# A change to a kernel

A Trainium2 kernel in raw Bass. Each change is traced through the code before it is run; then its result is given, and at the end why.

## The inputs

From the reference program:

~~~python
D_MODEL = 1024
BATCH = 1
SEQ = 512
DEPTH = 2
HEAD_DIM = 64
MIX_WIDTH = D_MODEL
A_HEADS = 4
DIFF_QK_DIM = HEAD_DIM // 2
DIFF_V_DIM = HEAD_DIM
B_HEADS = 6
C_HEADS = 6
DILATED_PATTERNS = ((128, 1), (512, 4), (2048, 16))
Q_BLOCK = 128
ROPE_THETA = 10000.0
D_FF = 2816
CONV_WIDTH = 3
NORM_EPS = 1e-6
SUBLN_EPS = 1e-5
FORGET_BIAS_INIT = 4.0
A_Q = A_HEADS * 2 * DIFF_QK_DIM
A_K = A_HEADS * 2 * DIFF_QK_DIM
A_V = A_HEADS * DIFF_V_DIM
B_W = B_HEADS * HEAD_DIM
C_W = C_HEADS * HEAD_DIM
IN_COLS = A_Q + A_K + A_V + 3 * B_W + 3 * C_W + C_HEADS
DEPTH_2 = 1
CHUNK = 64
N_MEM = 256
D_MIX = D_MODEL
D_RNN = D_MIX // 2
D_ATT = D_MIX - D_RNN
N_RNN_BLOCKS = 8
RNN_BLOCK = D_RNN // N_RNN_BLOCKS
CONV_WIDTH_2 = 4
RG_LRU_C = 8.0
N_ATT_HEADS = 8
ATT_HEAD_DIM = D_ATT // N_ATT_HEADS
LEFT_CHUNKS = 8
BAND = (LEFT_CHUNKS + 1) * CHUNK
REL_CLIP = 128
N_XHEADS = 4
XHEAD_DIM = D_MODEL // N_XHEADS
N_GROUPS = 4
EXPERTS_PER_GROUP = 8
N_EXPERTS = N_GROUPS * EXPERTS_PER_GROUP
def setup_inputs(seed=0):
    out = dict(first_inputs(seed))
    for name, value in second_inputs(seed + 1).items():
        if name != "x":
            out[name + "_2"] = value
    return out
def setup_inputs(seed=0):
    import zlib
    import numpy as np
    out = dict(_drawn_inputs(seed))
    spreads = {}
    factors = {'g_attn': 3.802,
     'subln_g': 3.404,
     'g_mlp': 3.593,
     'conv_b': 3.867,
     'rnn_ba_2': 8.0,
     'rnn_bx_2': 4.858,
     'gn_att_w_2': 3.18,
     'ln2_w_2': 8.0,
     'mem_norm_w_2': 8.0,
     'router_group_b_2': 64.0,
     'router_expert_b_2': 38.352,
     'final_norm_w_2': 7.772,
     'ln3_w_2': 8.0}
    for name, (base, spread) in spreads.items():
        noise = np.random.default_rng([zlib.crc32(name.encode()), seed]).standard_normal(out[name].shape)
        drawn = base * np.exp(spread * noise) if base else spread * noise
        out[name] = jnp.asarray(drawn.astype(out[name].dtype))
    for name, factor in factors.items():
        out[name] = (out[name] * factor).astype(out[name].dtype)
    return out
~~~

## The kernel

This version passes the check below. Parts that the changes do not touch are left out, as marked.

~~~python
import math
from contextlib import ExitStack
import numpy as np
import concourse.bass as bass
from concourse import mybir
P = 128
T = 512
NT = T // P
D = 1024
KD = D // P
DEPTH = 2
HD = 64
A_HEADS, B_HEADS, C_HEADS = 4, 6, 6
HEADS = A_HEADS + B_HEADS + C_HEADS
PAIRS = HEADS // 2
D_FF = 2816
FT = D_FF // P
FH = FT // 2
IN_COLS = 3 * D + C_HEADS
QUARTER = 256
RING = 5
NEG = -1.0e30
NORM_EPS, SUBLN_EPS, EPS2 = 1e-6, 1e-5, 1e-6
D_RNN = 512
CT = D_RNN // P
W_CONV2 = 4
HEADS2 = 8
XHEADS, XDIM = 4, 256
NMEM = 256
GROUPS, PER_GROUP = 4, 8
EXPERTS = GROUPS * PER_GROUP
D_EXP = 512
NR = GROUPS + EXPERTS
BLK = 128
BLOCKS = 40
ROWS = BLOCKS * BLK
IN_SLOTS, OUT_SLOTS, UP_SLOTS, DOWN_SLOTS = 12, 4, FH, (FH + 1) // 2
SLOTS = IN_SLOTS + OUT_SLOTS + 2 * (UP_SLOTS + DOWN_SLOTS)
assert SLOTS == 50 and SLOTS % RING == 0
HALVES = [2] * (IN_SLOTS + OUT_SLOTS) + ([2] * (UP_SLOTS + DOWN_SLOTS - 1) + [0]) * 2
CUM = [sum(HALVES[:i]) for i in range(SLOTS + 1)]
TILES = CUM[SLOTS]
IN2, OUT2 = 10, 4
SLOTS2 = IN2 + OUT2 + 16
MOD_CHUNKS = 6 * D // QUARTER
MOD_FIRST = 2 * D // QUARTER
MOD_PAIRS = (MOD_CHUNKS - MOD_FIRST) // 2
NEXT_PAIRS = MOD_FIRST // 2
QK_OF = {**{a: a for a in range(4)}, **{a: a - 2 for a in range(6, 12)}, **{a: a - 5 for a in range(15, 21)}}
V_OF = {4: 0, 5: 1, 12: 2, 13: 3, 14: 4, 21: 5, 22: 6, 23: 7}
ROPE = [0, 1, 2, 3, 6, 7, 8, 9, 10, 11]
QT = {"A": 0, "B": 4, "C": 10}
KT = {"A": 2, "B": 7, "C": 13}
C_GA, C_GM, C_CW, C_CB, C_SUB, C_LAM, C_MOD = 0, KD, 2 * KD, 2 * KD + 3 * FT, 2 * KD + 4 * FT, 105, 128
NPRM = 2 * KD + 4 * FT + 1
NCOL = C_MOD + 6 * KD
# ... lines 57 to 59 left out
K_CA, K_SA, K_CB, K_SB, K_MA, K_MB = (i * T for i in range(6))
K_ID, K_ON, K_OD, K_OR, K_BO, K_RA, K_RB, K_TRI = (6 * T + P * i for i in range(8))
K_SEL = K_TRI + P
K_TOK = K_SEL + C_HEADS * P
K_EI = K_TOK + NT
K_BB = K_EI + EXPERTS
NK = K_BB + BLOCKS
ATANH = [1 / 15, 1 / 13, 1 / 11, 1 / 9, 1 / 7, 1 / 5, 1 / 3]
N_LOGSIG = 14
ALU = mybir.AluOpType
ACT = mybir.ActivationFunctionType
AX = mybir.AxisListType
# ... lines 72 to 74 left out
def jobs_of_layer():
    out = []
    for kind, n, first in (("A", A_HEADS, 0), ("B", B_HEADS, A_HEADS), ("C", C_HEADS, A_HEADS + B_HEADS)):
        out += [(kind, h, first + h, qb) for h in range(n) for qb in range(NT)]
    return out
JOBS = jobs_of_layer()
MAPS = [2 if j[0] == "A" else 1 for j in JOBS]
UNIT0 = [sum(MAPS[:i]) for i in range(len(JOBS) + 1)]
UNITS = UNIT0[-1]
JOBS2 = [("D", h, h, qb) for h in range(HEADS2) for qb in range(NT)]
UNIT02 = list(range(len(JOBS2) + 1))
NS = 4
LAG = 3
CH_NORM, CH_ROPE, CH_MLP = 1, 2, 2
MLP_SLOTS = 2 * (UP_SLOTS + DOWN_SLOTS)
PIECE = KD * QUARTER // 2
CH_ATT = UNITS + sum(1 if m == 1 else 4 for m in MAPS)
CH_LAYER = 4 + 2 * CH_NORM + CH_ROPE * len(ROPE) + N_LOGSIG + CH_ATT + 2 + CH_MLP * FT
def build(nc, a):
    with ExitStack() as ctx:
        def sb(name, shape, dt=F32):
            return ctx.enter_context(nc.sbuf_tensor(name, shape, dt))
        def sem(name):
            return ctx.enter_context(nc.semaphore(name))
        shared = {"hT": [P, KD, T], "arena": [P, 26624], "S": [P, NS, T], "tmp": [P, 6 * T]}
        with ExitStack() as twins:
            hT_r, arena_r, S_r, tmp_r = [twins.enter_context(nc.sbuf_tensor(n + "_r", shape, F32R)) for n, shape in shared.items()]
        hT, arena, S, tmp = [sb(n, shape) for n, shape in shared.items()]
# ... lines 103 to 112 left out
        PT = arena[:, 22528:26624].rearrange("p (b k t) -> p b k t", b=2, k=NT)
        mod_w = arena[:, 22528:26624].rearrange("p (b k n) -> p b k n", b=2, k=KD)
        kc = sb("kc", [P, NK])
        ident, ones, onesD = kc[:, K_ID:K_ID + P], kc[:, K_ON:K_ON + P], kc[:, K_OD:K_OD + P]
        onesR, blk64 = kc[:, K_OR:K_OR + P], kc[:, K_BO:K_BO + P]
        toep = sb("toep", [P, 2, T])
        modacc = toep[:, :, :].rearrange("p a (b c) -> p (a b) c", c=QUARTER)
        sq = tmp[:, 0:2 * T].rearrange("p (b t) -> p b t", b=2)
        hn = tmp[:, 2 * T:4 * T].rearrange("p (b t) -> p b t", b=2)
        raw, t1 = sq, hn
        rot = tmp[:, 4 * T:6 * T].rearrange("p (b t) -> p b t", b=2)
        gpad = sb("gpad", [P, 2, T + 4])
# ... lines 125 to 128 left out
        std = sb("std", [P, T])
        rs = sb("rs", [P, T])
        pcall = sb("pcall", [P, DEPTH, NCOL])
        pc = sb("pc", [P, NCOL])
# ... lines 133 to 140 left out
        mx = sb("mx", [P, 3, 8])
        epsc = sb("epsc", [P, 3])
# ... lines 143 to 159 left out
        bank = [ctx.enter_context(nc.psum_tensor(f"bank{i}", [P, 512], F32)) for i in range(8)]
# ... lines 161 to 182 left out
            hi_ready lo_ready h_lo_ready gated_hi gated_lo_ready gpad_ready conv_done silu_done act_ready toep_in0 toep_in1 mem_in mem_sq mem_std mem_scaled
            mem_turned mem_ready conv2_ready gate_in gate_done gates_ready rec_act rec_u rec_ready router_in
            h_tok_turned h_tok_ready h_tok_out x_tok_turned x_tok_ready logits_done group_shifted second_shifted
            sel_exp sel_ready count_done dest_ready src_zeroed src_scattered src_in src_float src_turned
            plan_ready xe_in0 xe_in1 xe_turned xeT_ready w_e0 w_e1 w_e2 w_e3 w_e4 w_e5 gate_e_done
            up_e_done silu_e act_e actT_turned actT_ready e_down_done y_ready y_out0 y_out1 y_got0 y_got1 y_got2
            y_got3 y_used fin_sq fin_std fw_in out_ready out_sent"""
        s = {n: sem(n) for n in names.split()}
        h_dram, ys_dram, src_dram = a["h_scratch"], a["y_scratch"], a["src_scratch"]
        def w_wait(eng, l, i):
            per = SLOTS // RING
            eng.wait_ge(s[f"w_in{i % RING}"], l * (32 * per) + 32 * (i // RING + 1))
        def slot_read(eng, l, i):
            if HALVES[i]:
                eng.wait_ge(s["tiles_done"], tiles(l, CUM[i + 1]))
            else:
                eng.wait_ge(s["down_done"], l * 2 * KD + (2 * KD + (KD if i < SLOTS - 1 else 2 * KD)))
        def w_slot(memory, i, piece):
            at = (i % RING) * 2 * PIECE + piece * PIECE
            return memory[:, at:at + PIECE]
        def n_pieces(i):
            return 1 if HALVES[i] == 0 else 2
        def pieces(l, i):
            first = IN_SLOTS + OUT_SLOTS
            return l * sum(map(n_pieces, range(first, SLOTS))) + sum(map(n_pieces, range(first, i)))
        def next_layer(l):
            return nc.s_assert_within(l + 1, 1, DEPTH - 1, skip_runtime_bounds_check_because="the branch is taken for l < DEPTH - 1 only")
        def tiles(l, n):
            return l * TILES + TILES + n
        block = ctx.enter_context(nc.Block())
        @block.sync
        def _(sp):
# ... lines 215 to 219 left out
            sp.dma_start(xtok, a["x"].rearrange("b (t p) d -> p (b t) d", p=P)).then_inc(s["x_in"], 16)
            sp.dma_start(lamp[:, :, :, :], bass.AP(a["diff_lambda"].tensor, 0, [[0, P], [P, DEPTH], [32, 4], [1, 32]])).then_inc(s["lam_in"], 16)
            sp.dma_start(fb[:, :], a["forget_bias_t"]).then_inc(s["fb_in"], 16)
            for c in range(MOD_FIRST):
# ... lines 224 to 227 left out
            def load_mod(l, of, q, n):
                if q >= 2:
                    sp.wait_ge(s["mod_used"], l * MOD_CHUNKS + (MOD_FIRST + q - 1))
                w = a["w_mod"][bass.ds(of, 1)].rearrange("o (k p) n -> p (o k) n", p=P)
                sp.dma_start(mod_w[:, q % 2, :, :], w[:, :, n * QUARTER:(n + 1) * QUARTER]).then_inc(s[f"mod_next{q % 2}"], 16)
            def load_pair(l, pair):
                for q in (2 * pair, 2 * pair + 1):
                    if pair < MOD_PAIRS:
                        load_mod(l, l, q, MOD_FIRST + q)
                    else:
                        with sp.If(l < DEPTH - 1):
                            load_mod(l, next_layer(l), q, q - 2 * MOD_PAIRS)
            def slot_free(l, i):
                if i >= RING:
                    j, at = i - RING, l
                    base = lambda per, c: l * per + per + c
                else:
                    j = i - RING + SLOTS
                    base = lambda per, c: l * per + c
                if HALVES[j]:
                    sp.wait_ge(s["tiles_done"], base(TILES, CUM[j + 1]))
                else:
                    sp.wait_ge(s["down_done"], base(2 * KD, KD if j < SLOTS - 1 else 2 * KD))
            def load(i, dst, src):
                n, w = dst.shape[1:]
                for h in range(2):
                    at = (slice(0, P), slice(h * n // 2, (h + 1) * n // 2)) if n > 1 else (slice(0, P), slice(0, 1), slice(h * w // 2, (h + 1) * w // 2))
                    sp.dma_start(dst[at], src[at]).then_inc(s[f"w_in{i % RING}"], 16)
            def load_up(i, w_up, f):
                for h in range(2):
                    c = h * D_FF + f * P
                    sp.dma_start(wring[:, i % RING, :, h * P:(h + 1) * P], w_up[:, :, c:c + P]).then_inc(s[f"w_in{i % RING}"], 16)
# ... lines 260 to 309 left out
            def load_expert(b, par, parts, again):
                e = sp.value_load(blkE[0:1, bass.ds(b, 1)], min_val=0, max_val=EXPERTS - 1)
                has_rows = sp.value_load(blkU[0:1, bass.ds(b, 1)], min_val=0, max_val=1)
                with sp.If(has_rows > 0):
                    for m in parts:
                        if again:
                            sp.wait_ge(s[("gate_e_done", "up_e_done", "e_down_done")[m]], (b - 1) if m < 2 else (b - 1) * 2)
                        w = ew[m][bass.ds(e, 1)].rearrange("e (k p) n -> p (e k) n", p=P)
                        dst = ering[:, 3 * par + m, :].rearrange("p (k n) -> p k n", k=w.shape[1])
                        sp.dma_start(dst, w).then_inc(s[f"w_e{3 * par + m}"], 16)
# ... lines 320 to 333 left out
        def _(pe):
# ... lines 335 to 340 left out
            for i, n in enumerate((104, NPRM, NPRM, NPRM2)):
                nc.tensor.transpose(bank[i][:, 0:n], S[0:n, i, 0:P], ident[0:n, 0:n]).then_inc(s["rows_turned"], 1)
            pe.wait_ge(s["x_in"], 16)
            for k in range(KD):
# ... lines 345 to 350 left out
            def mod_sum(used, a4, n, b=6):
                pe.wait_ge(s["mod_used"], used)
                for j in range(2):
                    ins = mm(bank[b][:, 2 * n + j:2 * n + j + 1], modacc[:, a4, j * P:(j + 1) * P], ones[:, 0:1], start=True, stop=True)
                ins.then_inc(s["mod_turned"], 1)
            for c in range(MOD_FIRST):
                mod_sum(c + 1, c % 4, c)
            def pair_sum(l, pair):
                for q in (2 * pair, 2 * pair + 1):
                    if pair < MOD_PAIRS:
                        mod_sum(l * MOD_CHUNKS + (MOD_FIRST + q + 1), q % 4, MOD_FIRST + q)
                    else:
                        with pe.If(l < DEPTH - 1):
                            mod_sum(l * MOD_CHUNKS + (MOD_FIRST + q + 1), q % 4, q - 2 * MOD_PAIRS, 5)
            def norm(n):
                for k in range(KD):
                    pe.wait_ge(s["sq_ready"], n * KD + k + 1)
                    mm(bank[7][:, :], onesD, sq[:, k % 2, :], start=k == 0, stop=k == KD - 1).then_inc(s["sq_used"], 1)
            def feature_half(b, w, j, src, width=T):
                for k in range(KD):
                    ins = mm(b[:, 0:width], w[:, k, j * P:(j + 1) * P], src[:, k, 0:width], start=k == 0, stop=k == KD - 1)
                return ins
            def token_half(b, w, j, src, nt=NT):
                for t in range(nt):
                    for k in range(KD):
                        ins = mm(b[:, t * P:(t + 1) * P], src[:, k, t * P:(t + 1) * P], w[:, k, j * P:(j + 1) * P],
                                 start=k == 0, stop=k == KD - 1)
                return ins
            def split_mm(b, i, piece, at, hi, lo, start, stop):
                w_h = w_hi[i % 2][piece][:, at:at + P]
                mm(b[:, :], w_h, hi, start=start, stop=False)
                mm(b[:, :], w_h, lo, start=False, stop=False)
                return mm(b[:, :], w_slot(arena_r, i, piece)[:, at:at + P], hi, start=False, stop=stop)
            def attention(jobs, unit0, U, J, G, Q, scores):
                n = len(jobs)
                for j in range(n + LAG + 1):
                    if j < n:
                        for m in range(unit0[j + 1] - unit0[j]):
                            u = unit0[j] + m
                            if u >= NS:
                                pe.wait_ge(s["max_ready"], U + (u - NS + 1))
                            scores(jobs[j], m, bank[u % NS]).then_inc(s["s_done"], 1)
                    if LAG <= j < n + LAG:
                        jj = j - LAG
                        u, qb = unit0[jj + 1] - 1, jobs[jj][3]
                        pe.wait_ge(s["p_ready"], J + (jj + 1))
                        if jj >= 2:
                            pe.wait_ge(s["pt_ready"], J + (jj - 1))
                        for kb in range(qb + 1):
                            ins = nc.tensor.transpose(bank[4 + jj % 2][:, kb * P:(kb + 1) * P], S[:, u % NS, kb * P:(kb + 1) * P], ident)
                        ins.then_inc(s["t_done"], 1)
                    if j >= LAG + 1 and jobs[j - LAG - 1][3] == NT - 1:
                        g = jobs[j - LAG - 1][2]
                        pe.wait_ge(s["pt_ready"], J + (j - LAG))
                        if g % 2 == 0 and g >= 4:
                            pe.wait_ge(s["o_copied"], Q + (g // 2 - 1))
                        ob = bank[6 + g // 2 % 2]
                        for kb in range(NT):
                            ins = mm(ob[HD * (g % 2):HD * (g % 2) + HD, kb * P:T], v[:, kb, g * HD:(g + 1) * HD],
                                     PT[:, g % 2, kb, kb * P:T], start=kb == 0, stop=kb == NT - 1)
                        ins.then_inc(s["pv_done"], 1)
            def layer_scores(job, m, b):
                kind, h, g, qb = job
                w = (qb + 1) * P
                p0, K = (HD * (h % 2) + 32 * m, 32) if kind == "A" else (HD * (h % 2), HD)
                ins = mm(b[:, 0:w], qk[p0:p0 + K, QT[kind] + h // 2, qb * P:(qb + 1) * P],
                         qk[p0:p0 + K, KT[kind] + h // 2, 0:w], start=True, stop=kind != "C")
                if kind == "C":
                    ins = mm(b[:, 0:w], kc[0:C_HEADS, K_SEL + h * P:K_SEL + (h + 1) * P], F6[:, 0:w], start=False, stop=True)
                return ins
            with pe.Fori(0, DEPTH) as l:
                norm(2 * l)
                for h in range(2 * IN_SLOTS + 1):
                    if h < 2 * IN_SLOTS:
# ... lines 425 to 431 left out
                        half = feature_half if h in QK_OF else token_half
                        half(bank[h % 2], wring[:, i % RING, :, :], j, hT).then_inc(s["tiles_done"], 1)
                        if h % 2 and h >= 3:
                            pair_sum(l, h // 2 - 1)
                    if h - 1 in ROPE:
# ... lines 437 to 440 left out
                        R = K_RA if h - 1 < 4 else K_RB
                        mm(bank[2 + r % 2][:, :], kc[:, R:R + P], raw[:, r % 2, :], start=True, stop=True).then_inc(s["rot_done"], 1)
                pe.wait_ge(s["w6_in"], l * 16 + 16)
                pe.wait_ge(s["acc_copied"], l * 25 + 23)
                for k in range(KD):
                    ins = mm(bank[0][0:C_HEADS, :], wfz[:, k, :], hT[:, k, :], start=k == 0, stop=k == KD - 1)
                ins.then_inc(s["fz_done"], 1)
                pair_sum(l, MOD_PAIRS + NEXT_PAIRS - 1)
                pe.wait_ge(s["rope_done"], l * len(ROPE) + len(ROPE))
                pe.wait_ge(s["acc_copied"], l * 25 + 25)
                pe.wait_ge(s["decay_ready"], l + 1)
                attention(JOBS, UNIT0, l * UNITS, l * len(JOBS), l * HEADS, l * PAIRS, layer_scores)
                for t in range(2):
                    pe.wait_ge(s["sub_sq"], l * 2 + (t + 1))
                    mm(bank[2 + t][:, :], blk64, sq[:, t, :], start=True, stop=True).then_inc(s["sub_sum"], 1)
                pe.wait_ge(s["o_copied"], l * PAIRS + PAIRS)
                pe.wait_ge(s["sub_done"], l * 2 + 2)
                for d in range(KD):
                    i, j = IN_SLOTS + d // 2, d % 2
                    if j == 0:
                        w_wait(pe, l, i)
                    if d >= 2:
                        pe.wait_ge(s["x_updated"], l * 24 + (8 + d - 1))
                    feature_half(bank[d % 2], wring[:, i % RING, :, :], j, hT).then_inc(s["tiles_done"], 1)
                norm(2 * l + 1)
                i = IN_SLOTS + OUT_SLOTS
# ... lines 467 to 497 left out
            L = DEPTH
# ... lines 499 to 511 left out
            for h in range(2 * IN2):
# ... lines 513 to 517 left out
                half = feature_half if h < 16 else token_half
                half(bank[h % 2], wring[:, i % RING, :, :], j, hT).then_inc(s["tiles_done"], 1)
                if 8 <= h < 12:
                    c = h - 8
# ... lines 522 to 524 left out
                    for m in range(2):
                        mm(bank[2 + 2 * (c % 2) + m][:, :], wgate[:, m, c, :], xc[:, c, :], start=True, stop=True).then_inc(s["gate_done"], 1)
            acc2 = L * 25 + 2 * IN2
            pe.wait_ge(s["acc_copied"], acc2)
            pe.wait_ge(s["gates_ready"], 2 * CT)
            def scores2(job, m, b):
                _, h, g, qb = job
                w = (qb + 1) * P
                p0 = HD * (h % 2)
                return mm(b[:, 0:w], qk[p0:p0 + HD, 8 + h // 2, qb * P:(qb + 1) * P], qk[p0:p0 + HD, 12 + h // 2, 0:w], start=True, stop=True)
# ... lines 535 to 543 left out
            def to_x(i0, first):
                for d in range(KD):
                    i, j = i0 + d // 2, d % 2
                    if j == 0:
                        w_wait(pe, L, i)
                    if d >= 2:
                        pe.wait_ge(s["x_updated"], first + d - 1)
                    feature_half(bank[d % 2], wring[:, i % RING, :, :], j, hT).then_inc(s["tiles_done"], 1)
# ... lines 552 to 572 left out
            U, J = L * UNITS + len(JOBS2), L * len(JOBS) + len(JOBS2)
# ... lines 574 to 635 left out
            def turn_rows(par, n):
                pe.wait_ge(s[f"xe_in{par}"], n * 16 + 16)
                for k in range(KD):
                    ins = nc.tensor.transpose(bank[4 + k // 4][:, (k % 4) * P:(k % 4 + 1) * P], xs[:, par, k * P:(k + 1) * P], ident)
                ins.then_inc(s["xe_turned"], 1)
            def turn_act(b):
                pe.wait_ge(s["act_e"], b + 1)
                for k in range(4):
                    ins = nc.tensor.transpose(bank[6][:, k * P:(k + 1) * P], ea[:, k * P:(k + 1) * P], ident)
                ins.then_inc(s["actT_turned"], 1)
            def expert_in(b, par, n, m, has_rows):
                done = ("gate_e_done", "up_e_done")[m]
                with pe.If(has_rows > 0):
                    pe.wait_ge(s[f"w_e{3 * par + m}"], n * 16 + 16)
                    w = ering[:, 3 * par + m, :].rearrange("p (k n) -> p k n", k=KD)
                    for k in range(KD):
                        ins = mm(bank[m][:, :], xsT[:, par, k, :], w[:, k, :], start=k == 0, stop=k == KD - 1)
                    ins.then_inc(s[done], 1)
                with pe.Else():
                    pe.sem_inc(s[done], 1)
            def expert_down(b, par, n, first=False):
# ... lines 657 to 667 left out
                with pe.Else():
                    pe.sem_inc(s["e_down_done"], 2)
            def expert_block(b, par, n, nxt=True, level=2):
                has_rows = pe.value_load(blkU[0:1, bass.ds(b, 1)], min_val=0, max_val=1)
                pe.wait_ge(s["xeT_ready"], b + 1)
# ... lines 673 to 694 left out
        def _(act):
# ... lines 696 to 701 left out
            act.dma_start(wrt[:, :, :], a["router_w"].rearrange("(k p) n -> p k n", p=P)).then_inc(s["router_in"], 16)
            act.dma_start(rb[:, :], bass.AP(a["router_b"].tensor, 0, [[0, P], [1, NR]])).then_inc(s["router_in"], 16)
            act.wait_ge(s["cols_copied"], 1)
            af(small[:, 0:KD], small[:, 8:8 + KD], ACT.Silu).then_inc(s["silu_c"], 1)
            act.wait_ge(s["cols_copied"], 2)
            af(small[:, 20:24], small[:, 16:20], ACT.Exp).then_inc(s["lam_exp"], 1)
            act.wait_ge(s["lam2_abs"], 1)
            af(small[:, 40:44], small[:, 40:44], ACT.Exp, scale=-1.0).then_inc(s["lam2_exp"], 1)
            def norm(n, before, shift, split=False):
                for k in range(KD):
                    act.wait_ge(s["x_updated"], before + (k + 1))
                    if k >= 2:
                        act.wait_ge(s["sq_used"], n * KD + (k - 1))
                    af(sq[:, k % 2, :], xT[:, k, :], ACT.Square).then_inc(s["sq_ready"], 1)
                act.wait_ge(s["sq_used"], n * KD + KD)
                af(std[:, :], bank[7][:, :], ACT.Sqrt, bias=epsc[:, 0:1]).then_inc(s["std_ready"], 1)
                if shift is not None:
                    for k in range(KD):
                        act.wait_ge(s["hn_ready"], n * KD + (k + 1))
                        af((hT_r if split else hT)[:, k, :], hn[:, k % 2, :], ACT.Identity, bias=pc[:, shift + k:shift + k + 1]).then_inc(s["h_ready"], 1)
            def attention(jobs, unit0, U, J, G, Q, scale_of, out, after=None):
                n = len(jobs)
                for j in range(n + LAG + 2):
                    if j < n:
                        for m in range(unit0[j + 1] - unit0[j]):
                            u = unit0[j] + m
                            act.wait_ge(s["max_ready"], U + (u + 1))
                            w = (jobs[j][3] + 1) * P
                            af(S[:, u % NS, 0:w], S[:, u % NS, 0:w], ACT.Exp, scale=scale_of(jobs[j]), bias=mx[:, 1, u % 8:u % 8 + 1],
                               accum_out=mx[:, 2, u % 8:u % 8 + 1]).then_inc(s["exp_done"], 1)
                        if after is not None:
                            after(jobs[j])
                    if LAG <= j < n + LAG:
                        jj = j - LAG
                        _, _, g, qb = jobs[jj]
                        act.wait_ge(s["t_done"], J + (jj + 1))
                        if qb == 0 and g >= 2:
                            act.wait_ge(s["pv_done"], G + (g - 1))
                        af(PT[:, g % 2, 0:qb + 1, qb * P:(qb + 1) * P],
                           bank[4 + jj % 2][:, 0:(qb + 1) * P].rearrange("p (k q) -> p k q", q=P), ACT.Copy).then_inc(s["pt_ready"], 1)
                    if j >= LAG + 2 and jobs[j - LAG - 2][3] == NT - 1 and jobs[j - LAG - 2][2] % 2:
                        g = jobs[j - LAG - 2][2]
                        act.wait_ge(s["pv_done"], G + (g + 1))
                        af(out(g // 2), bank[6 + g // 2 % 2][:, :], ACT.Copy).then_inc(s["o_copied"], 1)
            def split_hi(l, n):
                i = IN_SLOTS + OUT_SLOTS + n
                w_wait(act, l, i)
                if n >= 2:
                    slot_read(act, l, i - 2)
                for piece in range(n_pieces(i)):
                    af(w_hi[i % 2][piece], w_slot(arena, i, piece), ACT.Copy).then_inc(s["hi_ready"], 1)
            def gated_split_hi(l, f):
                act.wait_ge(s["act_ready"], l * FT + (f + 1))
                af(gated_hi[:, f % FH, :], gated_full[:, f % FH, :], ACT.Copy).then_inc(s["gated_hi"], 1)
            with act.Fori(0, DEPTH) as l:
                act.wait_ge(s["table_ready"], l + 1)
                norm(2 * l, l * 24, SH1)
                for h in range(2 * IN_SLOTS):
                    act.wait_ge(s["tiles_done"], tiles(l, h + 1))
                    b = bank[h % 2]
                    if h in ROPE:
                        r = ROPE.index(h)
                        if r >= 2:
                            act.wait_ge(s["rope_done"], l * len(ROPE) + (r - 1))
                        af(raw[:, r % 2, :], b[:, :], ACT.Copy).then_inc(s["acc_copied"], 1)
                    elif h in QK_OF:
                        af(qk[:, QK_OF[h], :], b[:, :], ACT.Copy).then_inc(s["acc_copied"], 1)
# ... lines 769 to 771 left out
                act.wait_ge(s["fz_done"], l + 2)
                act.wait_ge(s["fb_in"], 16)
                af(z6[:, 0, :], bank[0][0:C_HEADS, :], ACT.Identity, bias=pc[0:C_HEADS, 106:107]).then_inc(s["acc_copied"], 1)
                act.wait_ge(s["z_abs"], l + 1)
                af(z6[:, 1, :], z6[:, 1, :], ACT.Exp, scale=-1.0).then_inc(s["z_exp"], 1)
                attention(JOBS, UNIT0, l * UNITS, l * len(JOBS), l * HEADS, l * PAIRS,
                          lambda job: (HD // 2 if job[0] == "A" else HD) ** -0.5, lambda p: hT[:, p, :])
                for t in range(2):
                    act.wait_ge(s["sub_sum"], l * 2 + (t + 1))
                    af(raw[:, t, :], bank[2 + t][:, :], ACT.Sqrt, bias=epsc[:, 1:2]).then_inc(s["sub_std"], 1)
                split_hi(l, 0)
                norm(2 * l + 1, l * 24 + 8, SH2, True)
                for n in range(MLP_SLOTS):
                    if n + 1 < MLP_SLOTS:
                        split_hi(l, n + 1)
                    hh, f = divmod(n, UP_SLOTS + DOWN_SLOTS)
                    if f >= UP_SLOTS:
                        continue
                    f += hh * FH
# ... lines 791 to 793 left out
                    if f >= 2:
                        act.wait_ge(s["conv_done"], l * FT + (f - 1))
                    af(gpad[:, f % 2, 2:T + 2], bank[4 * hh + 2 * (f % 2) + 1][:, :], ACT.Copy).then_inc(s["gpad_ready"], 1)
                    act.wait_ge(s["conv_done"], l * FT + (f + 1))
                    if f >= 2:
# ... lines 799 to 802 left out
            L = DEPTH
            act.wait_ge(s["mem_in"], 16)
            act.wait_ge(s["act_ready"], L * FT)
            for m in range(2):
                if m:
                    act.wait_ge(s["mem_sq"], m)
                af(tmp[:, 2 * T:4 * T], mem_tok[:, m, :], ACT.Square, accum_out=small[:, 24 + m:25 + m]).then_inc(s["mem_sq"], 1)
            act.wait_ge(s["mem_sq"], 2)
            af(small[:, 26:28], small[:, 24:26], ACT.Sqrt, scale=1.0 / D, bias=epsc[:, 0:1]).then_inc(s["mem_std"], 1)
            for k in range(KD):
                act.wait_ge(s["mem_turned"], k + 1)
                af(memT[:, k, :], bank[k % 2][:, 0:NMEM], ACT.Copy, scale=pc2[:, E_MEM + k:E_MEM + k + 1]).then_inc(s["mem_ready"], 1)
            def load_bias(h):
                act.dma_start(toep[:, h % 2, :], a["bias_rows"][h]).then_inc(s[f"toep_in{h % 2}"], 16)
# ... lines 817 to 820 left out
            for h in range(2 * IN2):
# ... lines 822 to 829 left out
                if 8 <= h < 12:
# ... lines 831 to 833 left out
                    for m, g in enumerate((r_gate, i_gate)):
                        act.wait_ge(s["gate_done"], 2 * c + m + 1)
                        at = (E_BA, E_BX)[m] + c
                        af(g, bank[2 + 2 * (c % 2) + m][:, :], ACT.Sigmoid, bias=pc2[:, at:at + 1]).then_inc(s["gates_ready"], 1)
                    act.wait_ge(s["gates_ready"], 2 * c + 1)
                    af(a_rec, r_gate, ACT.Exp, scale=pc2[:, NPRM2 + c:NPRM2 + c + 1]).then_inc(s["rec_act"], 1)
                    af(u_tmp, r_gate, ACT.Tanh, scale=pc2[:, NPRM2 + 4 + c:NPRM2 + 5 + c]).then_inc(s["rec_act"], 1)
                    act.wait_ge(s["rec_u"], c + 1)
                    af(u_tmp, h_rec, ACT.Sqrt).then_inc(s["rec_act"], 1)
                    af(g_rec, qk[:, 4 + c, :], ACT.Gelu_apprx_tanh).then_inc(s["rec_act"], 1)
            def next_bias(job):
                if job[3] == NT - 1 and job[1] + 2 < HEADS2:
                    load_bias(job[1] + 2)
            attention(JOBS2, UNIT02, L * UNITS, L * len(JOBS), L * HEADS, L * PAIRS, lambda job: HD ** -0.5, lambda p: hT[:, 4 + p, :], next_bias)
            for grp in range(2):
# ... lines 849 to 851 left out
                for k in range(CT):
# ... lines 853 to 856 left out
                    else:
                        act.wait_ge(s["rec_ready"], k + 1)
                        src = xc[:, k, :]
                    af(sq[:, k % 2, :], src, ACT.Square).then_inc(s["sq_ready"], 1)
                act.wait_ge(s["sq_used"], q0 + CT)
                af(std[:, :], bank[7][:, :], ACT.Sqrt, bias=epsc[:, 0:1]).then_inc(s["std_ready"], 1)
# ... lines 863 to 873 left out
            U, J, G = L * UNITS + len(JOBS2), L * len(JOBS) + len(JOBS2), L * HEADS + HEADS2
# ... lines 875 to 907 left out
            def send_rows(b, par):
                act.wait_ge(s["y_ready"], b * 2 + 2)
                act.dma_start(ys_dram[bass.ds(b * BLK, BLK), :], ysb[:, par, :]).then_inc(s[f"y_out{par}"], 16)
            def expert_silu(b, first=False):
                act.wait_ge(s["gate_e_done"], b + 1)
                if not first:
                    act.wait_ge(s["act_e"], b)
                af(eg, bank[0][:, :], ACT.Silu).then_inc(s["silu_e"], 1)
            def copy_act(b):
                act.wait_ge(s["actT_turned"], b + 1)
                af(eaT, bank[6][:, :].rearrange("p (k c) -> p k c", k=4), ACT.Copy).then_inc(s["actT_ready"], 1)
# ... lines 919 to 935 left out
        def _(dve):
            vec = nc.vector
            base = [0, 0]
            def link(ins):
                base[1] += 1
                ins.then_inc(s["chain"], 1)
                dve.wait_ge(s["chain"], base[0] + base[1])
            def stt(out, in0, sc, in1, op0, op1):
                return vec.scalar_tensor_tensor(out=out, in0=in0, scalar=sc, in1=in1, op0=op0, op1=op1)
# ... lines 945 to 997 left out
            def mod_acc(steps, w, acc):
                vec.tensor_scalar(acc, w[:, 0, :], small[:, 0:1], None, ALU.mult).then_inc(s["mod_step"], 1)
                for k in range(1, KD):
                    dve.wait_ge(s["mod_step"], steps + k)
                    ins = stt(acc, w[:, k, :], small[:, k:k + 1], acc, ALU.mult, ALU.add)
                    ins.then_inc(s["mod_step" if k < KD - 1 else "mod_used"], 1)
# ... lines 1004 to 1011 left out
            def mod_pair(l, pair):
                for q in (2 * pair, 2 * pair + 1):
                    dve.wait_ge(s[f"mod_next{q % 2}"], l * (8 * MOD_CHUNKS) + 16 * (q // 2 + 1))
                    if q >= 4:
                        dve.wait_ge(s["mod_turned"], l * MOD_CHUNKS + (MOD_FIRST + q - 3))
                    mod_acc((l * MOD_CHUNKS + (MOD_FIRST + q)) * (KD - 1), mod_w[:, q % 2, :, :], modacc[:, q % 4, :])
            def norm(n, g, table, shift, stds=None, out=hT, done="h_ready", split=None):
                dve.wait_ge(s["std_ready"], (n if stds is None else stds) + 1)
                link(vec.reciprocal(rs[:, :], std[:, :]))
                for k in range(KD):
                    if shift:
                        if k >= 1 and split is not None:
                            h_rest(split, n, k - 1)
                        if k >= 2:
                            dve.wait_ge(s["h_ready"], n * KD + (k - 1))
                            if split is not None:
                                dve.wait_ge(s["h_lo_ready"], split * KD + (k - 1))
                        stt(hn[:, k % 2, :], xT[:, k, :], table[:, g + k:g + k + 1], rs[:, :], ALU.mult, ALU.mult).then_inc(s["hn_ready"], 1)
                    else:
                        stt(out[:, k, :], xT[:, k, :], table[:, g + k:g + k + 1], rs[:, :], ALU.mult, ALU.mult).then_inc(s[done], 1)
            def h_rest(l, n, k):
                dve.wait_ge(s["h_ready"], n * KD + (k + 1))
                stt(h_lo[:, k, :], hn[:, k % 2, :], pc[:, SH2 + k:SH2 + k + 1], hT_r[:, k, :], ALU.add, ALU.subtract).then_inc(s["h_lo_ready"], 1)
            def split_lo(l, n):
                i = IN_SLOTS + OUT_SLOTS + n
                for piece in range(n_pieces(i)):
                    dve.wait_ge(s["hi_ready"], pieces(l, i) + (piece + 1))
                    vec.tensor_tensor(w_slot(arena_r, i, piece), w_slot(arena, i, piece), w_hi[i % 2][piece], ALU.subtract).then_inc(s["lo_ready"], 1)
            def gated_split_lo(l, f):
                dve.wait_ge(s["gated_hi"], l * FT + (f + 1))
                vec.tensor_tensor(gated_lo[:, f % FH, :], gated_full[:, f % FH, :], gated_hi[:, f % FH, :], ALU.subtract).then_inc(s["gated_lo_ready"], 1)
            def add_to_x(d, b, gate):
                if gate is None:
                    ins = vec.tensor_tensor(xT[:, d, :], xT[:, d, :], b[:, :], ALU.add)
                else:
                    ins = stt(xT[:, d, :], b[:, :], pc[:, gate + d:gate + d + 1], xT[:, d, :], ALU.mult, ALU.add)
                ins.then_inc(s["x_updated"], 1)
            def attention(jobs, unit0, U, J, scale_of, mask_of, before=None):
                n = len(jobs)
                job_of = [i for i in range(n) for _ in range(unit0[i + 1] - unit0[i])]
                for j in range(n + 1):
                    if j < n:
                        kind, h, g, qb = jobs[j]
                        w = (qb + 1) * P
                        if before is not None:
                            before(jobs[j])
                        for m in range(unit0[j + 1] - unit0[j]):
                            u = unit0[j] + m
                            dve.wait_ge(s["s_done"], U + (u + 1))
                            if u >= NS:
                                dve.wait_ge(s["t_done"], J + (job_of[u - NS] + 1))
                            c = u % 8
                            vec.memset(small[:, 59:60], 0.0)
                            link(vec.tensor_tensor_reduce(S[:, u % NS, 0:w], bank[u % NS][:, 0:w], mask_of(jobs[j])[:, T - w:T], 1.0, -3.0e38,
                                                          ALU.add, ALU.max, mx[:, 0, c:c + 1]))
                            vec.tensor_scalar(mx[:, 1, c:c + 1], mx[:, 0, c:c + 1], -scale_of(jobs[j]), None, ALU.mult).then_inc(s["max_ready"], 1)
                    if j >= 1:
                        jj = j - 1
                        kind, h, g, qb = jobs[jj]
                        w = (qb + 1) * P
                        u0, u1 = unit0[jj], unit0[jj + 1] - 1
                        dve.wait_ge(s["exp_done"], U + (u1 + 1))
                        for u in range(u0, u1 + 1):
                            link(vec.reciprocal(mx[:, 0, u % 8:u % 8 + 1], mx[:, 2, u % 8:u % 8 + 1]))
                        r = mx[:, 0, u0 % 8:u0 % 8 + 1]
                        if u1 == u0:
                            vec.tensor_scalar(S[:, u0 % NS, 0:w], S[:, u0 % NS, 0:w], r, None, ALU.mult).then_inc(s["p_ready"], 1)
                        else:
                            r1 = mx[:, 0, u1 % 8:u1 % 8 + 1]
                            link(vec.tensor_tensor(r1, r1, pc[:, C_LAM:C_LAM + 1], ALU.mult))
                            link(vec.tensor_scalar(S[:, u0 % NS, 0:w], S[:, u0 % NS, 0:w], r, None, ALU.mult))
                            stt(S[:, u1 % NS, 0:w], S[:, u1 % NS, 0:w], r1, S[:, u0 % NS, 0:w], ALU.mult, ALU.add).then_inc(s["p_ready"], 1)
            CH0 = base[1]
            with dve.Fori(0, DEPTH) as l:
                base[0], base[1] = l * CH_LAYER + CH0, 0
                dve.wait_ge(s["x_updated"], l * 24 + KD)
                link(vec.tensor_copy(pc[:, :].rearrange("p (o c) -> p o c", o=1), pcall[:, bass.ds(l, 1), :]))
                link(stt(pc[:, C_GA:C_GA + KD], pc[:, SC1:SC1 + KD], 1.0, pc[:, C_GA:C_GA + KD], ALU.add, ALU.mult))
                vec.tensor_copy(small[:, 61:62], pc[:, 0:1]).then_inc(s["table_ready"], 1)
                norm(2 * l, C_GA, pc, True)
                for r, h in enumerate(ROPE):
# ... lines 1093 to 1111 left out
                log_sigmoid(z6[:, 0, :], z6[:, 1, :], z6[:, 2, :], z6[:, 3, :], s["z_abs"], lambda: dve.wait_ge(s["z_exp"], l + 1))
                dve.wait_ge(s["mod_turned"], l * MOD_CHUNKS + (MOD_FIRST + 2 * MOD_PAIRS))
                link(vec.tensor_tensor(pc[:, GT1:NCOL], pc[:, GT1:NCOL], bank[6][:, 2 * KD:6 * KD], ALU.add))
                link(stt(pc[:, C_GM:C_GM + KD], pc[:, SC2:SC2 + KD], 1.0, pc[:, C_GM:C_GM + KD], ALU.add, ALU.mult))
                vec.tensor_tensor_scan(F6[:, :], one6[0:C_HEADS, :], z6[:, 3, :], 0.0, ALU.mult, ALU.add).then_inc(s["decay_ready"], 1)
                attention(JOBS, UNIT0, l * UNITS, l * len(JOBS), lambda job: (HD // 2 if job[0] == "A" else HD) ** -0.5,
                          lambda job: kc[:, K_MB:K_MB + T] if job[0] == "B" else kc[:, K_MA:K_MA + T])
                dve.wait_ge(s["o_copied"], l * PAIRS + 2)
                for t in range(2):
                    vec.tensor_tensor(sq[:, t, :], hT[:, t, :], hT[:, t, :], ALU.mult).then_inc(s["sub_sq"], 1)
                for t in range(2):
                    dve.wait_ge(s["sub_std"], l * 2 + (t + 1))
                    link(vec.reciprocal(hn[:, t, :], raw[:, t, :]))
                    stt(hT[:, t, :], hT[:, t, :], pc[:, C_SUB:C_SUB + 1], hn[:, t, :], ALU.mult, ALU.mult).then_inc(s["sub_done"], 1)
                for d in range(KD):
                    dve.wait_ge(s["tiles_done"], tiles(l, CUM[IN_SLOTS] + d + 1))
                    add_to_x(d, bank[d % 2], GT1)
                split_lo(l, 0)
                norm(2 * l + 1, C_GM, pc, True, split=l)
                h_rest(l, 2 * l + 1, KD - 1)
                for n in range(MLP_SLOTS):
                    if n + 1 < MLP_SLOTS:
                        split_lo(l, n + 1)
                    hh, f = divmod(n, UP_SLOTS + DOWN_SLOTS)
                    if f < UP_SLOTS:
# ... lines 1137 to 1142 left out
                        link(stt(y[:, f % 2, :], gpad[:, f % 2, 1:T + 1], col(1), y[:, f % 2, :], ALU.mult, ALU.add))
                        stt(y[:, f % 2, :], gpad[:, f % 2, 0:T], col(0), y[:, f % 2, :], ALU.mult, ALU.add).then_inc(s["conv_done"], 1)
                        dve.wait_ge(s["silu_done"], l * FT + (f + 1))
                        vec.tensor_tensor(gated_full[:, f % FH, :], sg[:, f % 2, :], bank[4 * hh + 2 * (f % 2)][:, :], ALU.mult).then_inc(s["act_ready"], 1)
# ... lines 1147 to 1154 left out
            L = DEPTH
# ... lines 1156 to 1172 left out
            for c in range(CT):
                dve.wait_ge(s["rec_act"], 4 * c + 2)
                link(vec.tensor_scalar(h_rec, u_tmp, 1.0, None, ALU.add))
                link(vec.reciprocal(h_rec, h_rec))
                stt(h_rec, h_rec, 2.0, u_tmp, ALU.mult, ALU.mult).then_inc(s["rec_u"], 1)
                dve.wait_ge(s["gates_ready"], 2 * c + 2)
                link(vec.tensor_tensor(xc[:, c, :], xc[:, c, :], i_gate, ALU.mult))
# ... lines 1180 to 1183 left out
            def ready_bias(job):
                if job[3] == 0:
                    h = job[1]
                    dve.wait_ge(s[f"toep_in{h % 2}"], 16 * (h // 2 + 1))
                    bias = toep[:, h % 2, :]
                    link(vec.tensor_scalar(bias, bias, float(HD) ** 0.5, None, ALU.mult))
                    link(vec.memset(toep[0:HD, h % 2, T - HD:T], NEG))
            attention(JOBS2, UNIT02, L * UNITS, L * len(JOBS), lambda job: HD ** -0.5, lambda job: toep[:, job[1] % 2, :], ready_bias)
            for grp, g in enumerate((E_GR, E_GA)):
# ... lines 1193 to 1196 left out
                for k in range(CT):
                    src = hT[:, CT + k, :] if grp else xc[:, k, :]
                    stt(hT[:, CT * grp + k, :], src, pc2[:, g + k:g + k + 1], rs[:, :], ALU.mult, ALU.mult).then_inc(s["h_ready"], 1)
            def to_x(i):
                for d in range(KD):
                    dve.wait_ge(s["tiles_done"], tiles(L, 2 * i + d + 1))
                    add_to_x(d, bank[d % 2], None)
            to_x(IN2)
            norm(7, E_LN2, pc2, False, stds=8)
            U, J = L * UNITS + len(JOBS2), L * len(JOBS) + len(JOBS2)
# ... lines 1207 to 1218 left out
                    vec.tensor_scalar(buf, buf, mx[:, 0, c:c + 1], None, ALU.mult).then_inc(s["p_ready"], 1)
# ... lines 1220 to 1224 left out
            def first_max(val, n, top, key, onehot):
                b = lambda x: x.unsqueeze(2).to_broadcast([P, NT, n])
                order = kc[:, K_EI:K_EI + n].unsqueeze(1).to_broadcast([P, NT, n])
                link(vec.tensor_reduce(top, val, AX.X, ALU.max))
                link(tt(key, val, b(top), ALU.is_ge))
                link(tt(key, key, order, ALU.mult))
                link(vec.tensor_reduce(rsm[:, 9, :], key, AX.X, ALU.max))
                link(tt(onehot, key, b(rsm[:, 9, :]), ALU.is_equal))
# ... lines 1233 to 1278 left out
            def expert_dve(b, par, n, level):
                dve.wait_ge(s["xe_turned"], b + 1)
                if level == 2:
                    dve.wait_ge(s["up_e_done"], b - 1)
                vec.tensor_copy(xsT[:, par, 0:4, :], bank[4][:, :].rearrange("p (k c) -> p k c", k=4))
                vec.tensor_copy(xsT[:, par, 4:8, :], bank[5][:, :].rearrange("p (k c) -> p k c", k=4)).then_inc(s["xeT_ready"], 1)
            def expert_out(b, par, n, level):
                dve.wait_ge(s["silu_e"], b + 1)
                dve.wait_ge(s["up_e_done"], b + 1)
                if level:
                    dve.wait_ge(s["actT_turned"], b)
                tt(ea, eg, bank[1][:, :], ALU.mult).then_inc(s["act_e"], 1)
            def expert_copy(b, par, n, level):
                if level == 2:
                    dve.wait_ge(s[f"y_out{par}"], n * 16)
                for c in range(2):
                    dve.wait_ge(s["e_down_done"], b * 2 + (c + 1))
                    vec.tensor_copy(ysb[:, par, c * T:(c + 1) * T], bank[2 + c][:, :]).then_inc(s["y_ready"], 1)
# ... lines 1297 to 1379 left out
def kernel(**inputs):
# ... lines 1381 to 1402 left out
    for n, x in give.items():
        send["in_" + n] = x
        a[n] = nc.dram_tensor("in_" + n, x.shape, F32, kind="ExternalInput").ap()
    a["out"] = nc.dram_tensor("out", (1, T, D), F32, kind="ExternalOutput").ap()
    a["h_scratch"] = nc.dram_tensor("h_scratch", (T, D), F32, kind="Internal").ap()
    a["y_scratch"] = nc.dram_tensor("y_scratch", (ROWS, D), F32, kind="Internal").ap()
    a["src_scratch"] = nc.dram_tensor("src_scratch", (ROWS, 1), I32, kind="Internal").ap()
# ... lines 1410 to 1412 left out
~~~

## The check

Each version is built for the chip and then run in the instruction-level simulator with its race detector on. The run must end, and the outputs must be finite and agree with the reference within bounds. A version can fail by a data race, a semaphore race, a deadlock, NaN or inf, wrong values, a read of memory that it has not written, or a refusal by the build. The simulator fills memory that was never written with NaN and refuses most reads of bytes that still belong to an earlier tile.

## Change 1, to the kernel above

~~~diff
--- before.py
+++ after.py
@@ -189,6 +189,8 @@
             y_got3 y_used fin_sq fin_std fw_in out_ready out_sent"""
         s = {n: sem(n) for n in names.split()}
         h_dram, ys_dram, src_dram = a["h_scratch"], a["y_scratch"], a["src_scratch"]
+        def probs(u):
+            return S[:, u % NS, :] if u % (2 * NS) < NS else tmp[:, (u % NS) * T:(u % NS + 1) * T]
         def w_wait(eng, l, i):
             per = SLOTS // RING
             eng.wait_ge(s[f"w_in{i % RING}"], l * (32 * per) + 32 * (i // RING + 1))
@@ -397,7 +399,7 @@
                         if jj >= 2:
                             pe.wait_ge(s["pt_ready"], J + (jj - 1))
                         for kb in range(qb + 1):
-                            ins = nc.tensor.transpose(bank[4 + jj % 2][:, kb * P:(kb + 1) * P], S[:, u % NS, kb * P:(kb + 1) * P], ident)
+                            ins = nc.tensor.transpose(bank[4 + jj % 2][:, kb * P:(kb + 1) * P], probs(u)[:, kb * P:(kb + 1) * P], ident)
                         ins.then_inc(s["t_done"], 1)
                     if j >= LAG + 1 and jobs[j - LAG - 1][3] == NT - 1:
                         g = jobs[j - LAG - 1][2]
@@ -727,7 +729,7 @@
                             u = unit0[j] + m
                             act.wait_ge(s["max_ready"], U + (u + 1))
                             w = (jobs[j][3] + 1) * P
-                            af(S[:, u % NS, 0:w], S[:, u % NS, 0:w], ACT.Exp, scale=scale_of(jobs[j]), bias=mx[:, 1, u % 8:u % 8 + 1],
+                            af(probs(u)[:, 0:w], probs(u)[:, 0:w], ACT.Exp, scale=scale_of(jobs[j]), bias=mx[:, 1, u % 8:u % 8 + 1],
                                accum_out=mx[:, 2, u % 8:u % 8 + 1]).then_inc(s["exp_done"], 1)
                         if after is not None:
                             after(jobs[j])
@@ -1058,11 +1060,11 @@
                         for m in range(unit0[j + 1] - unit0[j]):
                             u = unit0[j] + m
                             dve.wait_ge(s["s_done"], U + (u + 1))
-                            if u >= NS:
-                                dve.wait_ge(s["t_done"], J + (job_of[u - NS] + 1))
+                            if u >= 2 * NS:
+                                dve.wait_ge(s["t_done"], J + (job_of[u - 2 * NS] + 1))
                             c = u % 8
                             vec.memset(small[:, 59:60], 0.0)
-                            link(vec.tensor_tensor_reduce(S[:, u % NS, 0:w], bank[u % NS][:, 0:w], mask_of(jobs[j])[:, T - w:T], 1.0, -3.0e38,
+                            link(vec.tensor_tensor_reduce(probs(u)[:, 0:w], bank[u % NS][:, 0:w], mask_of(jobs[j])[:, T - w:T], 1.0, -3.0e38,
                                                           ALU.add, ALU.max, mx[:, 0, c:c + 1]))
                             vec.tensor_scalar(mx[:, 1, c:c + 1], mx[:, 0, c:c + 1], -scale_of(jobs[j]), None, ALU.mult).then_inc(s["max_ready"], 1)
                     if j >= 1:
@@ -1075,12 +1077,12 @@
                             link(vec.reciprocal(mx[:, 0, u % 8:u % 8 + 1], mx[:, 2, u % 8:u % 8 + 1]))
                         r = mx[:, 0, u0 % 8:u0 % 8 + 1]
                         if u1 == u0:
-                            vec.tensor_scalar(S[:, u0 % NS, 0:w], S[:, u0 % NS, 0:w], r, None, ALU.mult).then_inc(s["p_ready"], 1)
+                            vec.tensor_scalar(probs(u0)[:, 0:w], probs(u0)[:, 0:w], r, None, ALU.mult).then_inc(s["p_ready"], 1)
                         else:
                             r1 = mx[:, 0, u1 % 8:u1 % 8 + 1]
                             link(vec.tensor_tensor(r1, r1, pc[:, C_LAM:C_LAM + 1], ALU.mult))
-                            link(vec.tensor_scalar(S[:, u0 % NS, 0:w], S[:, u0 % NS, 0:w], r, None, ALU.mult))
-                            stt(S[:, u1 % NS, 0:w], S[:, u1 % NS, 0:w], r1, S[:, u0 % NS, 0:w], ALU.mult, ALU.add).then_inc(s["p_ready"], 1)
+                            link(vec.tensor_scalar(probs(u0)[:, 0:w], probs(u0)[:, 0:w], r, None, ALU.mult))
+                            stt(probs(u1)[:, 0:w], probs(u1)[:, 0:w], r1, probs(u0)[:, 0:w], ALU.mult, ALU.add).then_inc(s["p_ready"], 1)
             CH0 = base[1]
             with dve.Fori(0, DEPTH) as l:
                 base[0], base[1] = l * CH_LAYER + CH0, 0
~~~

### Trace

1. The hunks, in order.
 - Hunk 1 adds `probs(u)`. It gives `S[:, u % NS, :]` for u mod 8 in 0..3 and `tmp[:, (u%4)*T:(u%4+1)*T]` for u mod 8 in 4..7.
 - Hunk 2 makes the PE transpose into banks 4 and 5 read `probs(u)`.
 - Hunk 3 makes the ACT Exp work in place on `probs(u)`.
 - Hunk 4 changes the DVE wait on `t_done` from distance NS=4 to distance 8. The max reduction now writes `probs(u)`.
 - Hunk 5 moves the DVE scaling, and the two-map combination for kind A, to `probs`.
 - No semaphore increment changes.

2. Shapes and legality. `tmp` is `[P, 6*T]`, and `probs` reaches column 4T at most. Each view is `[P, 512]` fp32 in SBUF starting at partition 0. For kind A, u0 is even and u1 = u0+1, so both maps lie in the same half (for example 4 and 5 in `tmp[0:T]` and `tmp[T:2T]`). The `stt` has two SBUF inputs that both start in quadrant 0, so the different-quadrant hazard is absent. No buffer is added, so space does not change.

3. Who else owns these bytes? `sq = tmp[:, 0:2*T]`, `hn = tmp[:, 2*T:4*T]`, and `raw, t1 = sq, hn`. `rot` is at 4T..6T, outside the range. The norm, the rope and the sub-norm therefore share the four new slots. Both ends of each attention call need checking.

4. Reuse inside the attention. Units 0..7 take no `t_done` wait and name eight different regions. Unit 8 overwrites S slot 0 (unit 0): job_of[0]=0, so the wait is `t_done >= J+1`. For a middle trip, unit 40 overwrites unit 32, whose job is 16: the wait is `J+17`, posted after the transposes of job 16. For the last, unit 79 overwrites unit 71 (job 55): the wait is `J+56`. Kind A's first map is read by the `stt` before `p_ready`, and `t_done` follows that. Distance 8 matches eight slots, so these overwrites are ordered.

5. Does the looser wait expose `mx` or the score banks? `mx` has 8 columns indexed by `u % 8`. Column c is rewritten at u, after `t_done` for u-8, which follows that unit's Exp, reciprocal and scaling. The accumulator column is written by the Exp of u after `max_ready` of u, later than the DVE's reads for u-8. The score banks are still guarded by `pe.wait_ge(s["max_ready"], U + (u - NS + 1))`, and a PE score write of u follows the DVE's reduction of u-4. Both are ordered.

6. Can the waits lock up? The DVE waits for older transposes than before, and nothing else waits for more. At u=8 (job 4) the DVE needs the transposes of job 0. PE issues them in its iteration j=3, after the scores of units 6 and 7, which need `max_ready` 4. That closes.

7. Entry of the layer attention. The first write to `tmp` is unit 4 on the DVE, after `s_done >= U+5`. PE issued that score after `pe.wait_ge(s["rope_done"], l * len(ROPE) + len(ROPE))` and after the rotation matmuls that read `raw`. The DVE's own rope work is behind it, and ACT's copies into `raw` fed those matmuls. The norm's Squares were consumed through `sq_used` before `std_ready`, and the readers of `hn` on ACT posted `h_ready` before the projections ran. The entry holds.

8. Exit of the layer attention. UNITS = 4·4·2 + 24 + 24 = 80 over 64 jobs. Past the A jobs, job = unit − 16. The last four units are 76, 77, 78 and 79, with u mod 8 = 4, 5, 6 and 7, so they are in `tmp` at 0, T, 2T and 3T. In the code that follows, the DVE runs `dve.wait_ge(s["o_copied"], l * PAIRS + 2)` and then `vec.tensor_tensor(sq[:, t, :], hT[:, t, :], hT[:, t, :], ALU.mult)` for t=0,1. `sq[:, 0, :]` is exactly the region of unit 76 (job 60), and `sq[:, 1, :]` that of unit 77 (job 61). Has PE finished transposing them?

9. What the DVE knows at that point.
 - `o_copied` at l·8+2 covers pairs 0 and 1 only, which are the A heads and were copied long before. Job 60 belongs to head 15, in pair 7.
 - Its highest `t_done` wait is 56 (step 4).
 - It waited for `s_done` 80. PE issues the score of job 63 in iteration j=63 before the transposes of jj=60 in the same iteration, so this covers transposes through job 59 at most.
 - It waited for `exp_done` 80. ACT runs that Exp at the head of its iteration j=63. Its last `t_done` wait before it was in j=62 for jj=59, value 60. The transposes of job 60 need 61.
 - The `link` waits on `chain` concern the DVE alone.

 No chain reaches `t_done` 61 or 62.

10. The PE side. The transposes of jj=60 wait for `p_ready` 61 and `pt_ready` 59, then read all four 128-column blocks of `tmp[:, 0:T]` (qb=0 for job 60 means kb=0 only, since 60 mod 4 = 0). That last block count needs correcting: job 60 has qb=0 and reads columns 0..127 alone, while job 61 has qb=1 and reads `tmp[:, T:T+256]`. The `sub_sq` products write all 512 columns, so both overlaps exist. PE's wait for `sub_sq` orders only its later `blk64` matmul, not these reads before the DVE write.

11. Does queue order help? DVE and PE are separate engines, and the Trainium skill's architecture overview says that engines run in parallel and synchronise only through semaphores. In time, the DVE still has to do jobs 61 to 63 after posting `p_ready` 61, so the transpose may well be finished and the values right. The pair is still unordered. In the old code the last units lay in `S`, which the `sq` products do not touch.

12. Later writes at this exit. ACT's Sqrt into `raw` and the DVE reciprocal into `hn` follow `sub_sum`, posted by PE matmuls after all the transposes. Units 78 and 79 in `hn` are therefore safe. The race is confined to `sq`.

13. The second attention has 32 units, and its last four (28..31) are also in `tmp`. ACT's next Squares into `sq` come after its own `t_done` waits for all jobs, which covers them. The locations of `a_rec`, `u_tmp` and their neighbours are in left-out lines, so the entry there stays open. It comes later than the finding in any case.

14. Forecast. The eight-slot rotation itself, the `mx` columns and the score banks are ordered. The end of each layer's attention is not: the DVE's `sub_sq` writes into `tmp[:, 0:2*T]` and PE's transposes of units 76 and 77 share bytes with no semaphore between them, already at l=0. The missing order exists on every schedule, so the race detector should report it first. Wrong values would need the DVE to overtake PE and are less likely.

Verdict before the run: it fails with a data race (chance of passing: 4 in 100).

### Result

The version failed with a data race.

~~~text
RaceCondition: Single-core race (core 0)
WRITE(tmp) without proper synchronization with prior op READ(tmp) which is PE instruction #821, but this WRITE is only synchronized with PE instructions through #820.
Prior Instruction I-3054 :  PE Matmult wait:S[pt_ready]>=R[PE_tmp_3025] out=[dt.float32@bank4_set:[[512, 128], [1, 128]]] in=[dt.float32@kc_set+3072:[[4940, 128], [1, 128]], dt.float32@tmp_set:[[3072, 128], [1, 128]]] start_tensor_calc=True stop_tensor_calc=True is_transpose=True tile_size=(128, 128) tile_position=(0, 0)  update:S[t_done]++1
Current Instruction I-11788 : DVE TensorTensor wait:S[o_copied]>=R[DVE_tmp_11785] out=[dt.float32@tmp_set:[[3072, 128], [1, 512]]] in=[dt.float32@hT_set:[[4096, 128], [1, 512]], dt.float32@hT_set:[[4096, 128], [1, 512]]] op=AluOpType.mult  update:S[sub_sq]++1
~~~

## Trying a fix

Steps 8 to 10 found this: DVE I-11788, waiting on `o_copied`, overwrites `sq[:, 0, :]`, which PE #821 (I-3054) reads for job 60, while order reaches only #820. A repair must give DVE transpose completion before both `sub_sq` writes; waiting there keeps all eight slots.

~~~diff
--- before.py
+++ after.py
@@ -1120,4 +1120,5 @@
                           lambda job: kc[:, K_MB:K_MB + T] if job[0] == "B" else kc[:, K_MA:K_MA + T])
                 dve.wait_ge(s["o_copied"], l * PAIRS + 2)
+                dve.wait_ge(s["t_done"], l * len(JOBS) + len(JOBS))
                 for t in range(2):
                     vec.tensor_tensor(sq[:, t, :], hT[:, t, :], hT[:, t, :], ALU.mult).then_inc(s["sub_sq"], 1)
~~~

`t_done` at l·64 + 64 covers the transposes of jobs 60 and 61, so both squares follow them. It cannot lock: DVE has already posted the last `p_ready`, and PE needs no `sub_sq` for those transposes. No increment or `chain` count changes. The remaining risk is the second attention, whose entry likely reuses `tmp` after recurrence work in left-out lines; the visible `rec_act` waits make a hidden race less likely. Chance of passing: 86 in 100.

The patched version passed the check.

The run confirms that the added wait removes the reported race and uncovers no other failure; the patched version was not run on a chip. It cures the fault and keeps `probs` and the eight slots. "must give DVE transpose completion" is too strong, since products stored outside the bytes of `probs` need no such wait. A count of `l * len(JOBS) + 62` would do, so the products also lose their overlap with the transposes of jobs 62 and 63.

## Why change 1 failed

The rule that decides the case is in the Trainium skill's architecture overview: engines run in parallel, only semaphores order them, and unsynced access to the same memory is a real hazard. Before the change, `S` held the probabilities, so the `sub_sq` products touched no bytes that the transposes read. A chip could be harmed too (not run).

The trace in hindsight. Steps 8 to 10 decided it. Step 10 has one false phrase, "read all four 128-column blocks of `tmp[:, 0:T]`": with qb=0 job 60 reads one block of 128 columns, as the step itself then says. The race of unit 77 with `sq[:, 1, :]` follows from the same waits, but the message names only t=0, and no run tested it alone. Step 13 left the entry of the second attention open on left-out lines. The patched version keeps `probs` and passed, so in the simulator that doubt did not materialise.

To carry over. When a kernel's rotating buffers are extended into scratch that other phases share, check each access after the loop that touches those bytes against the last accesses to them in the loop, and the loop's first writes against the accesses before it. The wait distance inside the loop does not cover the final slots.
